# Pair sums of the expert search moved from the vector engine to GpSimd, curve rows moved to the scalar engine, earlier row fetches, and re-spaced loads on the sync queue

A Trainium2 kernel in raw Bass, reviewed for correctness before it was run.

## The reference

~~~python
import math
import jax, jax.numpy as jnp
from jax import lax
import numpy as np
D_MODEL = 1024
BATCH = 1
SEQ = 128
DEPTH = 1
DEC_BATCH = 1
DEC_SEQ = 512
PAST_LEN = 128
GRID_W = 64
N_DIFF_HEADS = 4
DIFF_HEAD_DIM = 64
ATT_WIDTH = N_DIFF_HEADS * 2 * DIFF_HEAD_DIM
N_FOURIER_GROUPS = 4
FOURIER_GROUP_DIM = 128
FOURIER_WIDTH = N_FOURIER_GROUPS * FOURIER_GROUP_DIM
MIX_WIDTH = ATT_WIDTH + FOURIER_WIDTH
IN_WIDTH = 3 * ATT_WIDTH + FOURIER_WIDTH
ROPE_BASE = 10000.0
Q_BLOCK = 128
N_PEER_HEADS = 8
PEER_KEY_DIM = 256
N_KEYS = 128
N_EXPERTS = N_KEYS * N_KEYS
PEER_TOPK = 16
TOKEN_BLOCK = 128
EPS = 1e-6
kernel_name = "hybrid_diffattn_fnet_peer_dit_step"
def rmsnorm(x, g):
    x32 = x.astype(jnp.float32)
    y = x32 * lax.rsqrt(jnp.mean(x32 * x32, axis=-1, keepdims=True) + EPS)
    return y.astype(x.dtype) * g
def modulation(cond, w_mod, b_mod):
    m = jax.nn.silu(cond) @ w_mod + b_mod
    return jnp.split(m[..., None, :], 6, axis=-1)
def axial_rope(n_tok):
    rows = n_tok // GRID_W
    row = jnp.repeat(jnp.arange(rows), GRID_W).astype(jnp.float32)
    col = jnp.tile(jnp.arange(GRID_W), rows).astype(jnp.float32)
    nf = DIFF_HEAD_DIM // 4
    inv = ROPE_BASE ** (-jnp.arange(nf, dtype=jnp.float32) / nf)
    ar = row[:, None] * inv
    ac = col[:, None] * inv
    ang = jnp.concatenate([ar, ar, ac, ac], axis=-1)
    return jnp.cos(ang)[:, None, None, :], jnp.sin(ang)[:, None, None, :]
def apply_rope(x, cos, sin):
    a, b, c, d = jnp.split(x, 4, axis=-1)
    rot = jnp.concatenate([-b, a, -d, c], axis=-1)
    return (x.astype(jnp.float32) * cos + rot.astype(jnp.float32) * sin).astype(x.dtype)
def split_in(h, w_in):
    B, S, _ = h.shape
    z = h @ w_in
    q = z[..., :ATT_WIDTH].reshape(B, S, N_DIFF_HEADS, 2, DIFF_HEAD_DIM)
    k = z[..., ATT_WIDTH:2 * ATT_WIDTH].reshape(B, S, N_DIFF_HEADS, 2, DIFF_HEAD_DIM)
    v = z[..., 2 * ATT_WIDTH:3 * ATT_WIDTH].reshape(B, S, N_DIFF_HEADS, 2 * DIFF_HEAD_DIM)
    f = z[..., 3 * ATT_WIDTH:]
    return q, k, v, f
def diff_lambda(lq1, lk1, lq2, lk2, lam_init):
    return (jnp.exp(jnp.sum((lq1 * lk1).astype(jnp.float32)))
            - jnp.exp(jnp.sum((lq2 * lk2).astype(jnp.float32))) + lam_init)
def diff_attention(q, k, v, lam):
    B, Sq, H, _, d = q.shape
    nb = Sq // Q_BLOCK
    scale = d ** -0.5
    qb = q.reshape(B, nb, Q_BLOCK, H, 2, d).swapaxes(0, 1)
    def block(qblk):
        s = jnp.einsum('bqhmd,bkhmd->mbhqk', qblk, k).astype(jnp.float32) * scale
        p = jax.nn.softmax(s, axis=-1)
        w = p[0] - lam * p[1]
        return jnp.einsum('bhqk,bkhe->bqhe', w.astype(v.dtype), v)
    o = lax.map(block, qb)
    return o.swapaxes(0, 1).reshape(B, Sq, H, 2 * d)
def fourier_mix(f, w_f):
    B, S, _ = f.shape
    fg = f.reshape(B, S, N_FOURIER_GROUPS, FOURIER_GROUP_DIM).astype(jnp.float32)
    spec = jnp.fft.fft2(fg, axes=(1, 3), norm='ortho').real.astype(f.dtype)
    return jnp.einsum('bsgc,gce->bsge', spec, w_f).reshape(B, S, FOURIER_WIDTH)
def mixer_merge(att, four, subln_g, lam_init, w_out):
    B, S = att.shape[:2]
    a = rmsnorm(att, subln_g) * (1.0 - lam_init)
    m = jnp.concatenate([a.reshape(B, S, ATT_WIDTH), four], axis=-1)
    return m @ w_out
def peer(h, w_query, sub_keys, expert_u, expert_v):
    B, S, D = h.shape
    T = B * S
    hf = h.reshape(T, D)
    q = (hf @ w_query).reshape(T, N_PEER_HEADS, 2, PEER_KEY_DIM // 2)
    s = jnp.einsum('thpk,hpnk->thpn', q, sub_keys)
    s1, i1 = lax.top_k(s[:, :, 0], PEER_TOPK)
    s2, i2 = lax.top_k(s[:, :, 1], PEER_TOPK)
    cand = (s1[..., :, None] + s2[..., None, :]).reshape(T, N_PEER_HEADS, PEER_TOPK * PEER_TOPK)
    cand_idx = (i1[..., :, None] * N_KEYS + i2[..., None, :]).reshape(T, N_PEER_HEADS, PEER_TOPK * PEER_TOPK)
    top_s, pos = lax.top_k(cand, PEER_TOPK)
    idx = jnp.take_along_axis(cand_idx, pos, axis=-1)
    g = jax.nn.softmax(top_s.astype(jnp.float32), axis=-1).astype(h.dtype)
    nb = T // TOKEN_BLOCK
    nk = N_PEER_HEADS * PEER_TOPK
    hb = hf.reshape(nb, TOKEN_BLOCK, D)
    ib = idx.reshape(nb, TOKEN_BLOCK, nk)
    gb = g.reshape(nb, TOKEN_BLOCK, nk)
    def block(args):
        hx, ix, gx = args
        a = jax.nn.gelu(jnp.einsum('tkd,td->tk', expert_u[ix], hx), approximate=False)
        return jnp.einsum('tk,tkd->td', gx * a, expert_v[ix])
    out = lax.map(block, (hb, ib, gb))
    return out.reshape(B, S, D)
def setup_inputs(seed: int = 0) -> dict:
    key = jax.random.key(seed)
    ks = jax.random.split(key, 24)
    f32 = jnp.float32
    nrm = lambda k, shp, sc: jax.random.normal(k, shp, f32) * sc
    D = D_MODEL
    cshape = (DEC_BATCH, DEPTH, PAST_LEN, N_DIFF_HEADS, 2 * DIFF_HEAD_DIM)
    return {
        "x_prompt": nrm(ks[0], (BATCH, SEQ, D), 1.0),
        "x_sample": nrm(ks[1], (DEC_BATCH, DEC_SEQ, D), 1.0),
        "cache_k": nrm(ks[2], cshape, 1.0),
        "cache_v": nrm(ks[3], cshape, 1.0),
        "c": nrm(ks[4], (DEC_BATCH, D), 1.0),
        "c_ctx": nrm(ks[5], (D,), 1.0),
        "w_mod": nrm(ks[6], (DEPTH, D, 6 * D), D ** -0.5),
        "b_mod": nrm(ks[7], (DEPTH, 6 * D), 0.01),
        "norm1_g": 1.0 + nrm(ks[8], (DEPTH, D), 0.05),
        "w_in": nrm(ks[9], (DEPTH, D, IN_WIDTH), D ** -0.5),
        "lam_q1": nrm(ks[10], (DEPTH, DIFF_HEAD_DIM), 0.1),
        "lam_k1": nrm(ks[11], (DEPTH, DIFF_HEAD_DIM), 0.1),
        "lam_q2": nrm(ks[12], (DEPTH, DIFF_HEAD_DIM), 0.1),
        "lam_k2": nrm(ks[13], (DEPTH, DIFF_HEAD_DIM), 0.1),
        "subln_g": 1.0 + nrm(ks[14], (DEPTH, 2 * DIFF_HEAD_DIM), 0.05),
        "w_fourier": nrm(ks[15], (DEPTH, N_FOURIER_GROUPS, FOURIER_GROUP_DIM, FOURIER_GROUP_DIM), FOURIER_GROUP_DIM ** -0.5),
        "w_out": nrm(ks[16], (DEPTH, MIX_WIDTH, D), MIX_WIDTH ** -0.5),
        "norm2_g": 1.0 + nrm(ks[17], (DEPTH, D), 0.05),
        "w_query": nrm(ks[18], (DEPTH, D, N_PEER_HEADS * PEER_KEY_DIM), D ** -0.5),
        "sub_keys": nrm(ks[19], (DEPTH, N_PEER_HEADS, 2, N_KEYS, PEER_KEY_DIM // 2), (PEER_KEY_DIM // 2) ** -0.5),
        "expert_u": nrm(ks[20], (DEPTH, N_EXPERTS, D), D ** -0.5),
        "expert_v": nrm(ks[21], (DEPTH, N_EXPERTS, D), 0.5),
        "final_g": 1.0 + nrm(ks[22], (D,), 0.05),
    }
def reference(x_prompt, x_sample, cache_k, cache_v, c, c_ctx, w_mod, b_mod, norm1_g, w_in,
              lam_q1, lam_k1, lam_q2, lam_k2, subln_g, w_fourier, w_out, norm2_g,
              w_query, sub_keys, expert_u, expert_v, final_g):
    B, S, _ = x_prompt.shape
    Bd, Sd, _ = x_sample.shape
    P = cache_k.shape[2]
    cos, sin = axial_rope(Sd)
    xp, xs = x_prompt, x_sample
    new_k, new_v = [], []
    for l in range(DEPTH):
        lam_init = 0.8 - 0.6 * math.exp(-0.3 * l)
        lam = diff_lambda(lam_q1[l], lam_k1[l], lam_q2[l], lam_k2[l], lam_init)
        sh1, sc1, g1, sh2, sc2, g2 = modulation(c_ctx, w_mod[l], b_mod[l])
        h = rmsnorm(xp, norm1_g[l]) * (1 + sc1) + sh1
        q, k, v, f = split_in(h, w_in[l])
        att = diff_attention(q, k, v, lam)
        four = fourier_mix(f, w_fourier[l])
        xp = xp + g1 * mixer_merge(att, four, subln_g[l], lam_init, w_out[l])
        h2 = rmsnorm(xp, norm2_g[l]) * (1 + sc2) + sh2
        xp = xp + g2 * peer(h2, w_query[l], sub_keys[l], expert_u[l], expert_v[l])
        new_k.append(k.reshape(B, S, N_DIFF_HEADS, 2 * DIFF_HEAD_DIM))
        new_v.append(v)
        sh1, sc1, g1, sh2, sc2, g2 = modulation(c, w_mod[l], b_mod[l])
        h = rmsnorm(xs, norm1_g[l]) * (1 + sc1) + sh1
        q, k, v, f = split_in(h, w_in[l])
        q = apply_rope(q, cos, sin)
        k = apply_rope(k, cos, sin)
        ck = cache_k[:, l].reshape(Bd, P, N_DIFF_HEADS, 2, DIFF_HEAD_DIM)
        k_all = jnp.concatenate([ck, k], axis=1)
        v_all = jnp.concatenate([cache_v[:, l], v], axis=1)
        att = diff_attention(q, k_all, v_all, lam)
        four = fourier_mix(f, w_fourier[l])
        xs = xs + g1 * mixer_merge(att, four, subln_g[l], lam_init, w_out[l])
        h2 = rmsnorm(xs, norm2_g[l]) * (1 + sc2) + sh2
        xs = xs + g2 * peer(h2, w_query[l], sub_keys[l], expert_u[l], expert_v[l])
    y_prompt = rmsnorm(xp, final_g)
    y_sample = rmsnorm(xs, final_g)
    state_k = jnp.stack(new_k, axis=1)
    state_v = jnp.stack(new_v, axis=1)
    return (y_prompt, y_sample, state_k, state_v)
_drawn_inputs = setup_inputs
def setup_inputs(seed=0):
    import zlib
    import numpy as np
    out = dict(_drawn_inputs(seed))
    spreads = {}
    factors = {'lam_q1': 5.712}
    for name, (base, spread) in spreads.items():
        noise = np.random.default_rng([zlib.crc32(name.encode()), seed]).standard_normal(out[name].shape)
        drawn = base * np.exp(spread * noise) if base else spread * noise
        out[name] = __import__('jax').numpy.asarray(drawn.astype(out[name].dtype))
    for name, factor in factors.items():
        out[name] = (out[name] * factor).astype(out[name].dtype)
    return out
~~~

## The kernel before

This version passed the check below.

Parts that the change does not touch are left out, as marked.

~~~python
import math
from contextlib import ExitStack
import numpy as np
import concourse.bass as bass
from concourse import mybir
ds = bass.ds
P = 128
D = 1024
KD = D // P
NBLK = 5
NSMP = 4
H = 4
DH = 64
NC = 512
HC = NC // 2
MOD_CH = 12
MOD_FIRST = 6
IN_CH = 4
OUT_CH = 2
KEYS_S = 640
PH = 8
TOPK = 16
NCAND = 80
NKEY = 128
SLOTS = PH * TOPK
LAM_INIT = 0.8 - 0.6 * math.exp(-0.3 * 0)
EPS = 1e-6
NEG = -3.0e38
WRING = 3
NB1 = NKEY
NDEN = 3
TD = NDEN * P
PAIRS = NB1 // 2
SPARSE = (4, 0)
RPB = 4
RR = 8
SEG = NB1 // 4
ORDER = (1, 2, 3, 4, 0)
FIN = (4, 0, 1, 2, 3)
QUAD = 4
QUADS = P // QUAD
HALFQ = QUADS // 2
HT2 = NBLK * P // 2
QJOBS = PH * 4
GROUPS = PH * NBLK // 2
SPAN = 32
SPANQ = SPAN // QUAD
GCUT = (0, 8, PAIRS)
TWICE = PAIRS // 2
HB = P // 2
LR, RR1 = 4, 4
AIDED = RR1 - 1
# ... lines 53 to 105 left out
def program(nc, xall, condT, w_mod, b_mod, norm1_g, w_in, lam4, subln_g, w_fourier, w_out, norm2_g,
# ... lines 107 to 109 left out
    ALU, ACT, AX = mybir.AluOpType, mybir.ActivationFunctionType, mybir.AxisListType
    B1, B2 = Banks(_phase1_jobs(), 8), Banks(_phase2_jobs(), 8)
    ctx = ExitStack()
    with ctx:
        def sb(name, shape, dt=f32):
            return ctx.enter_context(nc.sbuf_tensor(name, shape, dt))
        def sem(name):
            return ctx.enter_context(nc.semaphore(name))
# ... lines 118 to 137 left out
        ARENA = 51200
        with ExitStack() as over:
            def laid(name, shape, dt):
                return over.enter_context(nc.sbuf_tensor(name, shape, dt))
# ... lines 142 to 160 left out
        with nc.sbuf_tensor("arena_w", [P, ARENA - WO], f32) as arena_w:
            pass
        def cutout(lo, n, rows=slice(0, P)):
            return arena[rows, lo:lo + n] if lo < WO else arena_w[rows, lo - WO:lo - WO + n]
        X = cutout(XO, 5120).rearrange("p (b d) -> p b d", b=NBLK)
# ... lines 166 to 175 left out
        M = cutout(MO, 6144).rearrange("p (c w d) -> p c w d", c=2, w=3)
# ... lines 177 to 183 left out
        lhs1 = [cutout(lo + w * 512, 512).rearrange("p (t n) -> p t n", t=QUAD)
                for lo in (WO + 16384, CO + 12288) for w in range(2)]
        rhs1 = [cutout(CO + 13312 + w * 512, 512).rearrange("p (t n) -> p t n", t=QUAD) for w in range(2)] + [rhs_more[:, :, :],
                cutout(BO + 3072, 512).rearrange("p (t n) -> p t n", t=QUAD)]
        onehot = cutout(BO + 4096, 1024).bitcast(bf16).rearrange("p (j s) -> p j s", j=TOPK)
        besti = cutout(XO, 1280).bitcast(u32).rearrange("p (b h w j) -> p b h w j", b=NBLK, h=PH, w=2)
        best = cutout(XO + 1280, 640).rearrange("p (r b h w j) -> p r b h w j", r=2, b=NBLK, h=2, w=2)
        top = cutout(XO + 1920, 640).rearrange("p (b h j) -> p b h j", b=NBLK, h=PH)
        pos = cutout(XO + 2560, 640).bitcast(u32).rearrange("p (b h j) -> p b h j", b=NBLK, h=PH)
        cand = cutout(XO + 3200, 2 * NCAND).rearrange("p (h n) -> p h n", h=2)
        cand2 = cutout(XO + 3360, 2 * NCAND).rearrange("p (h n) -> p h n", h=2)
        rest = cutout(XO + 3520, 512).rearrange("p (i j n) -> p i j n", i=2, j=2)
        idxf = cutout(XO + 3520, 128).bitcast(bf16).rearrange("p (w j h) -> p w j h", h=PH, w=2)
        ranks = cutout(XO + 3648, 128).bitcast(bf16).rearrange("p (w n) -> p w n", w=2)
        far, rowf, colf, lowf = [cutout(XO + lo, 64).bitcast(bf16) for lo in (3776, 3840, 3904, 3968)]
        posb = cutout(XO + 4032, 128).bitcast(u32).rearrange("p (h j) -> p h j", h=PH)
        selT = cutout(XO + 4160, 512).rearrange("p (i j t) -> p i j t", i=2, j=2)
        key2 = cutout(XO + 4672, 192).bitcast(bf16).rearrange("p (c n) -> p c n", c=3)
        identb = cutout(XO + 4864, 64).bitcast(bf16)
# ... lines 203 to 217 left out
        XF = late[:, 0:NBLK * D].rearrange("p (b d) -> p b d", b=NBLK)
# ... lines 219 to 238 left out
        V = creg[:, 5632:8704].rearrange("p (b n) -> p b n", b=6)
# ... lines 240 to 244 left out
        F = creg[:, 9984:12544].rearrange("p (b n) -> p b n", b=NBLK)
# ... lines 246 to 251 left out
        x1_d = nc.dram_tensor("x1_scratch", (NBLK * P, D), f32, kind="Internal").ap()
        gates_d = nc.dram_tensor("gates_scratch", (PAIRS, P, 2 * NDEN, 2, HB), f32, kind="Internal").ap()
        ps = ctx.enter_context(nc.psum_tensor("ps", [P, 8, NC], f32))
# ... lines 255 to 267 left out
        s_scores = sem("s_scores"); s_amax = sem("s_amax"); s_exp = sem("s_exp"); s_w = sem("s_w")
        s_wT = sem("s_wT"); s_wTc = sem("s_wTc"); s_pv = sem("s_pv"); s_praw = sem("s_praw"); s_asq = sem("s_asq"); s_avar = sem("s_avar")
        s_arstd = sem("s_arstd"); s_att = sem("s_att"); s_attT = sem("s_attT"); s_mix = sem("s_mix")
        s_fill2 = sem("s_fill2"); s_h2hi = sem("s_h2hi"); s_dve2 = sem("s_dve2")
        s_qhi = sem("s_qhi"); s_qlo = sem("s_qlo"); s_qlop = sem("s_qlop"); s_qfill = sem("s_qfill"); s_qev = sem("s_qev"); s_score = sem("s_score"); s_taken = sem("s_taken")
        s_x1 = sem("s_x1"); s_sq2 = sem("s_sq2"); s_var2 = sem("s_var2"); s_rstd2 = sem("s_rstd2"); s_h2 = sem("s_h2")
        s_top = sem("s_top"); s_gexp = sem("s_gexp"); s_idx = sem("s_idx"); s_gate = sem("s_gate")
        s_staged = sem("s_staged"); s_ix = sem("s_ix")
        s_spill = sem("s_spill"); s_xf = sem("s_xf")
        s_selT = sem("s_selT"); s_selfill = sem("s_selfill"); s_diff = sem("s_diff"); s_key2 = sem("s_key2"); s_stackfill = sem("s_stackfill"); s_stack = sem("s_stack"); s_curve = sem("s_curve"); s_tab = sem("s_tab"); s_lhs1 = sem("s_lhs1"); s_rhs1 = sem("s_rhs1"); s_rhs1p = sem("s_rhs1p")
        s_gq = sem("s_gq"); s_gev = sem("s_gev"); s_gout = [sem(f"s_gout{i}") for i in range(2)]
        s_gpart = [sem(f"s_gpart{i}") for i in range(len(GCUT) - 1)]; s_acc0 = sem("s_acc0")
        s_uin = [sem(f"s_uin{i}") for i in range(2)]
        s_vin = [sem(f"s_vin{i}") for i in range(2)]
        s_gin = [sem(f"s_gin{i}") for i in range(2)]
        s_uhi = sem("s_uhi"); s_ulo = sem("s_ulo"); s_vhi = sem("s_vhi"); s_vlo = sem("s_vlo")
        s_a = sem("s_a"); s_ge = sem("s_ge"); s_c = sem("s_c"); s_chi = sem("s_chi"); s_clo = sem("s_clo")
        s_v = sem("s_v")
        s_row = [sem(f"s_row{i}") for i in range(RR)]
# ... lines 287 to 289 left out
        CHUNK = chunk_order()
        DFT_C = MOD_CH + IN_CH
        OUT_C = DFT_C + 1
        CHUNKS = OUT_C + OUT_CH
        IN_ORDER = {"k": 0, "q": 1, "v": 2, "f": 3}
        IN_COL = {"q": 0, "k": 1, "v": 2, "f": 3}
# ... lines 296 to 303 left out
        UNITS = [(b, h) for b in range(NBLK) for h in range(H)]
# ... lines 305 to 308 left out
        def _(sp):
# ... lines 310 to 334 left out
            for b in range(NBLK):
                sp.wait_ge(s_x1, 2 * (b + 1))
                sp.dma_start(x1_d[b * P:(b + 1) * P, :], X[:, b]).then_inc(s_spill, 16)
            sp.wait_ge(s_fill2, B2.pos[("merge", 4, 1)] + 1)
            sp.dma_start(wq_in[1], w_query_v[:, :, NC:2 * NC]).then_inc(s_wq[1], 16)
# ... lines 340 to 351 left out
            def load_u(n, r):
                sp.dma_start(U_in[:, r], u_block(n)).then_inc(s_uin[r], 16)
            def load_v(n, r):
                sp.dma_start(V_in[:, r], v_block(n)).then_inc(s_vin[r], 16)
            def load_gates(i, g):
# ... lines 357 to 361 left out
            for b in range(1, NDEN + 1):
                for half in range(2):
                    sp.wait_ge(s_gev, QUADS * (b - 1) + QUADS // 2 * (half + 1))
                    to = gates_d[:, :, 2 * (b - 1) + half].rearrange("m p e t -> p m (e t)")
                    held = gbuf[:, half].rearrange("p (m e) t -> p m (e t)", e=2)
                    if b < NDEN or half == 0:
                        sp.dma_start(to, held).then_inc(s_gout[half], 16)
                        if b == NDEN:
                            for n in range(2, 4):
                                sp.wait_ge(s_ulo, n - 1)
                                load_u(n, n % 2)
                            sp.wait_ge(s_vlo, 1)
                            load_v(2, 0)
                        continue
                    for r in range(len(GCUT) - 1):
                        pairs = slice(GCUT[r], GCUT[r + 1])
                        sp.dma_start(to[:, pairs], held[:, pairs]).then_inc(s_gpart[r], 16)
            sp.wait_ge(s_vlo, 2)
            load_v(3, 1)
            for part in s_gpart:
                sp.wait_ge(part, 16)
            def load_pair(i, g):
                for j in range(2):
                    n = i * 2 + j
                    sp.wait_ge(s_ulo, n - 1)
                    load_u(n, j)
                    sp.wait_ge(s_vlo, n - 1)
                    load_v(n, j)
                    if j == 0:
                        sp.wait_ge(s_c, n - 2)
                        load_gates(i, g)
            with sp.Fori(1, TWICE // 4) as i:
                for g in range(2):
                    load_pair(i * 2 + g, g)
            sp.wait_ge(s_spill, 16 * NBLK)
            for b in range(NBLK):
                sp.dma_start(XF[:, b], x1_d[b * P:(b + 1) * P, :]).then_inc(s_xf, 16)
            sp.dma_start(fing, final_g.unsqueeze(0).broadcast_to([P, D])).then_inc(s_fing, 16)
            with sp.Fori(TWICE // 4, TWICE) as i:
                for g in range(2):
                    load_pair(i * 2 + g, g)
            for n, b in enumerate(FIN):
                sp.wait_ge(s_y, n + 1)
                sp.dma_start(y[b * P:(b + 1) * P, :], XF[:, b]).then_inc(s_out, 16)
            sp.wait_ge(s_out, 16 * (NBLK + 2))
        @block.gpsimd
        def _(pool):
            pool.iota(iota[:, :], pattern=[[1, NKEY]], base=0, channel_multiplier=0,
                      allow_small_or_imprecise_dtypes=True).then_inc(s_setp, 1)
            pool.memset(powe[:, :], -0.5).then_inc(s_setp, 1)
            pool.wait_ge(s_setp, 2)
# ... lines 413 to 432 left out
            for b in range(NBLK):
                pool.wait_ge(s_var2, b + 1)
                pool.tensor_tensor(rstd[:, b:b + 1], ss[:, b:b + 1], powe[:, 0:1], ALU.pow).then_inc(s_rstd2, 1)
            def stage_rows(k, i, g, count):
                at = (2 * i + g) * RR
                src = idx[:, k, at:at + RR] if isinstance(i, int) else idx[:, k, ds(at, RR)]
                pool.tensor_copy(idxn[:, g, :], src).then_inc(s_ix, 1)
                pool.wait_ge(s_ix, 2 * i + g + count + 1)
                pool.sem_inc(s_staged, 1)
            def fetch(table, i, g, count, row, first):
                if first and row == 0:
                    pool.wait_ge(s_gout[0], 16 * NDEN)
                if first and row == 6:
                    pool.wait_ge(s_gq, QUADS * NDEN)
                if first and row == 7:
                    pool.wait_ge(s_gate, NBLK)
                if not first and row % 2 == 0:
                    pool.wait_ge(s_used, ((2 * i + g + count) * RR + row) - RR + 2)
                    pool.sem_inc(s_staged, 1)
                pool.indirect_dma_start(
                    out=rowr[row], out_offset=None, in_=table,
                    in_offset=bass.IndirectOffsetOnAxis(ap=idxn[:, g, row:row + 1], axis=0)
                ).then_inc(s_row[row], 16)
            def sixteen(table, k, i, count, first=False):
                for g in range(2):
                    stage_rows(k, i, g, count)
                    for row in range(RR):
                        fetch(table, i, g, count, row, first and g == 0)
            def gate_rows(b, p):
                q = (b - 1) * QUADS + p
                if p == AIDED:
                    pool.wait_ge(s_selT, b)
                if q >= RR1:
                    pool.wait_ge(s_gq, q - RR1 + 1)
                for t in range(QUAD):
                    at = p * QUAD + t
                    ins = pool.tensor_scalar(rhs1[AIDED][:, t, :], iota[:, :], selT[:, b % 2, 0, at:at + 1],
                                             selT[:, b % 2, 1, at:at + 1], ALU.is_equal, ALU.mult)
                ins.then_inc(s_rhs1p, 1)
            pool.wait_ge(s_mix, NBLK)
            pool.tensor_scalar(slope, iota[:, :], -2.0, None, ALU.mult).then_inc(s_tab, 1)
            pool.tensor_tensor(n2, iota[:, :], iota[:, :], ALU.mult).then_inc(s_tab, 1)
            pool.wait_ge(s_tab, 2)
            pool.tensor_copy(n2high, n2).then_inc(s_tab, 1)
            pool.wait_ge(s_tab, 3)
            pool.tensor_tensor(n2low, n2, n2high, ALU.subtract).then_inc(s_tab, 1)
            pool.tensor_scalar(n2top, n2high, ident[:, 96:97], None, ALU.mult).then_inc(s_tab, 1)
            pool.wait_ge(s_tab, 5)
            pool.tensor_scalar(n2low, n2low, ident[:, 97:98], None, ALU.mult).then_inc(s_tab, 1)
            pool.wait_ge(s_tab, 6)
            pool.tensor_tensor(n2rows, n2top, n2low, ALU.add).then_inc(s_tab, 1)
            pool.wait_ge(s_tab, 7)
            pool.wait_ge(s_qfill, 8)
            def token_of(lo):
                return ident[lo:lo + SPAN, lo:lo + SPAN].rearrange("p (q t) -> p q t", q=SPANQ).unsqueeze(3).broadcast_to(
                    [SPAN, SPANQ, QUAD, NKEY])
            def by_key(t):
                return t.unsqueeze(1).unsqueeze(1).broadcast_to([SPAN, SPANQ, QUAD, NKEY])
            for ci in (2, 3):
                for k in range(KD):
                    pool.wait_ge(s_qhi, KD * ci + k + 1)
                    pool.tensor_tensor(wq_lo[ci][:, k, :], wq_in[ci][:, k, :], wq_hi[ci][:, k, :].bitcast(f32),
                                       ALU.subtract).then_inc(s_qlop, 1)
                pool.wait_ge(s_qlop, KD * (ci - 1))
                if ci == 2:
                    pool.tensor_tensor(curve[0:32], token_of(0), by_key(slope[0:32]), ALU.mult).then_inc(s_curve, 1)
                    pool.wait_ge(s_curve, 1)
            for i, lo in enumerate((32, 64)):
                pool.tensor_copy(curve[lo:lo + SPAN], token_of(lo)).then_inc(s_curve, 1)
                pool.wait_ge(s_curve, 2 + i)
            pool.tensor_copy(curve[96:128], by_key(n2rows[96:128])).then_inc(s_curve, 1)
            pool.wait_ge(s_curve, 4)
            pool.wait_ge(s_qfill, 24)
            pool.memset(stack[96:128], 1.0).then_inc(s_curve, 1)
            pool.wait_ge(s_curve, 5)
            for b in range(1, NDEN + 1):
                for p in range(AIDED, QUADS, RR1):
                    gate_rows(b, p)
            pool.wait_ge(s_idx, 1)
            sixteen(expert_u, 0, 0, 0, True)
            pool.memset(cutout(XO, 2 * D), 0.0).then_inc(s_acc0, 1)
            with pool.Fori(1, SLOTS // 16) as i:
                sixteen(expert_u, 0, i, 0)
            pool.wait_ge(s_idx, 2)
            for n, (table, k) in enumerate(((expert_u, 1), (expert_v, 0), (expert_v, 1))):
                with pool.Fori(0, SLOTS // 16) as i:
                    sixteen(table, k, i, (n + 1) * SLOTS // RR)
            for n, b in enumerate(FIN):
                pool.wait_ge(s_var3, n + 1)
                pool.tensor_tensor(rstd[:, b:b + 1], ss[:, b:b + 1], powe[:, 0:1], ALU.pow).then_inc(s_rstd3, 1)
        @block.scalar
        def _(act):
            act.dma_start(cond[:, :, :], condT).then_inc(s_cond, 16)
            act.dma_start(bmod, b_mod).then_inc(s_bmod, 16)
            act.dma_start(ident[:, :], ident_d).then_inc(s_const, 16)
            act.dma_start(lamv[:, :, :], lam4.unsqueeze(0).broadcast_to([P, 4, DH])).then_inc(s_const, 16)
            act.dma_start(gsub[:, :], subln_g.unsqueeze(1)).then_inc(s_const, 16)
            act.dma_start(gbc[:, 0, :], norm1_g.unsqueeze(0).broadcast_to([P, D])).then_inc(s_gbc, 16)
            act.dma_start(gbc[:, 1, :], norm2_g.unsqueeze(0).broadcast_to([P, D])).then_inc(s_gbc, 16)
            act.dma_start(ktc, cache_k).then_inc(s_kc, 16)
            act.wait_ge(s_cond, 16)
            act.wait_ge(s_set, 1)
            act.activation(sig, cond[:, :, :], ACT.Exp, scale=-1.0).then_inc(s_exps, 1)
            act.wait_ge(s_lamsum, 1)
            act.activation(lam[:, 2:4], lam[:, 0:2], ACT.Exp).then_inc(s_lamexp, 1)
# ... lines 538 to 557 left out
            def heads_out(name, dst):
                act.activation(dst, bank1(*name).rearrange("p (h t) -> p h t", h=H), ACT.Copy,
                               scale=DH ** -0.5 if name[1] == "q" else 1.0).then_inc(s_act1, 1)
            heads_out(("keyT", "cache"), kT[:, :, P:2 * P])
            def weights_high(ci):
# ... lines 563 to 674 left out
            def att_out(b):
                act.wait_ge(s_attT, b + 1)
                act.activation(mixT[:, 0:4, b * P:(b + 1) * P], ps[:, 7, :].rearrange("p (h t) -> p h t", h=H),
                               ACT.Copy, scale=lam[:, 7:8]).then_inc(s_mix, 1)
            act.wait_ge(s_lam, 1)
            act.wait_ge(s_bc, 4 * MOD_CH)
# ... lines 681 to 719 left out
            turned_high(4)
            for m in range(QJOBS):
                h, z_, w = m // 4, m // 2 % 2, m % 2
                act.wait_ge(s_qfill, m + 1)
                if h >= 2:
                    act.wait_ge(s_score, NBLK * (h - 1))
                act.copy(qT2[:, h % 2, w, z_ * HT2:(z_ + 1) * HT2], ps[:, 4 + m % 4, 0:HT2]).then_inc(s_qev, 1)
                if m % 8 < 4 and m < 24:
                    query_high(m // 8 + 1, range(m % 8 * 2, m % 8 * 2 + 2))
            def one_hot(q):
                act.wait_ge(s_diff, q + 1)
                if q >= LR:
                    act.wait_ge(s_gq, q - LR + 1)
                act.activation(lhs1[q % LR], ps[:, 6 + q % 2, :].rearrange("p (t n) -> p t n", t=QUAD),
                               ACT.Relu, bias=1.0, scale=-1.0).then_inc(s_lhs1, 1)
            def stack_out(b):
                act.wait_ge(s_stackfill, b)
                act.copy(stack[0:96, b % 2], ps[0:96, 1, :].rearrange("p (g n) -> p g n", g=4)).then_inc(s_stack, 1)
            def sel_out(b):
                act.wait_ge(s_selfill, b)
                act.copy(selT[:, b % 2], ps[:, 0, 0:2 * P].rearrange("p (w t) -> p w t", w=2)).then_inc(s_selT, 1)
            def share_exps(n):
                act.wait_ge(s_top, n + 1)
                act.activation(top[:, n], top[:, n], ACT.Exp).then_inc(s_gexp, 1)
            def split_u(n, r, k):
                act.wait_ge(s_uin[r], 16 * k)
                act.copy(U_hi[:, r], U_in[:, r]).then_inc(s_uhi, 1)
            def split_v(n, r, k, first):
                act.wait_ge(s_vin[r], 16 * k)
                if not first:
# ... lines 750 to 756 left out
            for q in range(NDEN * QUADS):
# ... lines 758 to 762 left out
                act.copy(gbuf[:, p // HALFQ, :, at:at + QUAD],
                         ps[:, 2 + q % 4, :].rearrange("p (t n) -> p n t", t=QUAD)).then_inc(s_gev, 1)
                if q + LR - 1 < NDEN * QUADS:
                    one_hot(q + LR - 1)
# ... lines 767 to 778 left out
            share_exps(NDEN + 1)
            def experts(i, first, last):
                for j in range(2):
                    n = i * 2 + j
# ... lines 783 to 792 left out
            def dots_gelu(k):
                act.wait_ge(s_used, (k + 1) * SLOTS)
                act.activation(dots[:, k, :], dots[:, k, :], ACT.Gelu).then_inc(s_gelu, 1)
            act.wait_ge(s_gout[0], 16 * NDEN)
            act.wait_ge(s_gout[1], 16 * (NDEN - 1))
            act.wait_ge(s_gpart[0], 16)
            for g in range(2):
                act.dma_start(gate_in[:, g], gates_d[g].rearrange("p c e t -> p (c e t)")).then_inc(s_gin[g], 16)
# ... lines 801 to 820 left out
        def _(dve):
# ... lines 822 to 975 left out
            def att_norm(b):
                dve.wait_ge(s_arstd, b + 1)
                a = att[b % 2].rearrange("p (h e) -> p h e", h=H)
                dve.tensor_tensor(a, a, ss4[:, 1, :].unsqueeze(2).broadcast_to([P, H, P]), ALU.mult).then_inc(s_att, 1)
            neg_max(0)
            for i in range(len(UNITS) + 5):
# ... lines 982 to 995 left out
            def make_h2(b):
                c = min(b, 1)
                dve.wait_ge(s_sq2, b + 1)
                dve.tensor_scalar(ss[:, b:b + 1], ss[:, b:b + 1], 1.0 / D, EPS, ALU.mult, ALU.add).then_inc(s_var2, 1)
                dve.wait_ge(s_rstd2, b + 1)
                link(dve.scalar_tensor_tensor(out=H2[b], in0=X[:, b], scalar=rstd[:, b:b + 1],
                                              in1=M[:, c, SC2, :], op0=ALU.mult, op1=ALU.mult))
                dve.tensor_tensor(H2[b], H2[b], M[:, c, SH2, :], ALU.add).then_inc(s_h2, 1)
            def merge(b, half):
                c = min(b, 1)
# ... lines 1006 to 1010 left out
                dve.wait_ge(s_dve2, B2.emptied(B2.pos[("merge", b, half)])[1])
                dve.tensor_tensor(X[:, b, cols], X[:, b, cols], H2[b][:, cols], ALU.add).then_inc(s_x1, 1)
            def turned_low(b):
                for half in range(2):
                    dve.wait_ge(s_h2hi, 2 * b + half + 1)
                    at = (slice(None), slice(4 * half, 4 * half + 4), slice(b * P, (b + 1) * P))
                    dve.tensor_tensor(hT_lo[at], bank2("h2T", b, half).rearrange("p (k t) -> p k t", k=4),
                                      hT_hi[at].bitcast(f32), ALU.subtract).then_inc(s_dve2, 1)
            def query_low(ci, ks):
                for k in ks:
                    dve.wait_ge(s_qhi, KD * ci + k + 1)
# ... lines 1022 to 1045 left out
            turned_low(4)
            def note(ins):
                steps[0] += 1
                ins.then_inc(s_step, 1)
                return steps[0]
            quads = [0]
            def gate_quads(b, count):
                for _ in range(count if b else 0):
                    gate_rows(b, quads[0] % QUADS)
                    quads[0] += 2 if quads[0] % RR1 == AIDED - 1 else 1
            made = [0, 0]
            def pair_sums(n, g):
                b2 = best[:, g % 2, n]
                dve.tensor_tensor(cand[:, :, 0:16], b2[:, :, 0, 0:1].broadcast_to([P, 2, 16]), b2[:, :, 1, :], ALU.add)
                dve.tensor_tensor(cand[:, :, 72:80], b2[:, :, 0, 8:16], b2[:, :, 1, 0:1].broadcast_to([P, 2, 8]), ALU.add)
                made[0] = made[1] = note(dve.tensor_tensor(
                    cand[:, :, 16:72].rearrange("p h (i j) -> p h i j", i=7),
                    b2[:, :, 0, 1:8].unsqueeze(3).broadcast_to([P, 2, 7, 8]),
                    b2[:, :, 1, 0:8].unsqueeze(2).broadcast_to([P, 2, 7, 8]), ALU.add))
            def pair_first(n, g):
                for hh in range(2):
                    dve.wait_ge(s_step, made[hh])
                    made[hh] = note(dve.max(top[:, n, 2 * g + hh, 0:8], cand[:, hh, :]))
            def pair_rest(n, g):
                for hh in range(2):
                    dve.wait_ge(s_step, made[hh])
                    made[hh] = note(dve.match_replace(cand2[:, hh, :], top[:, n, 2 * g + hh, 0:8], cand[:, hh, :], NEG))
                for hh in range(2):
                    dve.max_index(pos[:, n, 2 * g + hh, 0:8], top[:, n, 2 * g + hh, 0:8], cand[:, hh, :])
            def pair_second(n, g):
                for hh in range(2):
                    dve.wait_ge(s_step, made[hh])
                    made[hh] = note(dve.max(top[:, n, 2 * g + hh, 8:16], cand2[:, hh, :]))
            def pair_last(n, g):
                for hh in range(2):
                    dve.wait_ge(s_step, made[hh])
                    made[hh] = note(dve.max_index(pos[:, n, 2 * g + hh, 8:16], top[:, n, 2 * g + hh, 8:16], cand2[:, hh, :]))
            def key_tops(i, paired):
                chains = [(c, w) for c in (2 * i, 2 * i + 1) for w in range(2)]
                def at(c, w):
                    h, n = c // NBLK, c % NBLK
                    return (best[:, h // 2 % 2, n, h % 2, w, :], besti[:, n, h, w, :], rest[:, c % 2, w, :],
                            ps[:, c % 4, w * NKEY:(w + 1) * NKEY])
                done = []
                for c, w in chains:
                    if w == 0:
                        dve.wait_ge(s_score, c + 1)
                    values, _, _, bank = at(c, w)
                    done.append(note(dve.max(values[:, 0:8], bank)))
                if paired:
                    pair_sums(*paired)
                for k, (c, w) in enumerate(chains):
                    values, _, others, bank = at(c, w)
                    dve.wait_ge(s_step, done[k])
                    done[k] = note(dve.match_replace(others, values[:, 0:8], bank, NEG))
                for c, w in chains:
                    values, places_, _, bank = at(c, w)
                    ins = dve.max_index(places_[:, 0:8], values[:, 0:8], bank)
                    if w:
                        ins.then_inc(s_taken, 1)
                if paired:
                    pair_first(*paired)
                for k, (c, w) in enumerate(chains):
                    values, _, others, _ = at(c, w)
                    dve.wait_ge(s_step, done[k])
                    done[k] = note(dve.max(values[:, 8:16], others))
                if paired:
                    pair_rest(*paired)
                for k, (c, w) in enumerate(chains):
                    values, places_, others, _ = at(c, w)
                    dve.wait_ge(s_step, done[k])
                    done[k] = note(dve.max_index(places_[:, 8:16], values[:, 8:16], others))
                if paired:
                    pair_second(*paired)
                    pair_last(*paired)
            def select(n, bd=0, share=(0, 0, 0, 0)):
                b = ORDER[n]
                link(dve.tensor_copy(gsum[:, 1, :], top[:, n, :, 0]))
                dve.tensor_tensor(top[:, n], top[:, n],
                                  gsum[:, 1, :].unsqueeze(2).broadcast_to([P, PH, TOPK]),
                                  ALU.subtract).then_inc(s_top, 1)
# ... lines 1127 to 1136 left out
                if n:
                    dve.wait_ge(s_selfill, min(n, NDEN))
                for w in range(2):
                    gate_quads(bd, share[2 * w])
# ... lines 1141 to 1150 left out
                if n < NDEN:
                    dve.tensor_copy(key2[:, 0, :], sel[:, 1, :])
                    link(dve.tensor_tensor(square, sel[:, 1, :], sel[:, 1, :], ALU.mult))
                    link(dve.tensor_copy(key2[:, 1, :], square))
                    dve.tensor_tensor(key2[:, 2, :], square, key2[:, 1, :], ALU.subtract).then_inc(s_key2, 1)
                if b in SPARSE:
                    dve.scalar_tensor_tensor(out=idx[:, SPARSE.index(b), :], in0=sel[:, 0, :], scalar=float(NKEY), in1=sel[:, 1, :],
                                             op0=ALU.mult, op1=ALU.add).then_inc(s_idx, 1)
            def gate_weights(n):
                b = ORDER[n]
# ... lines 1161 to 1163 left out
                dve.tensor_tensor(gates[:, min(b, 1), :].rearrange("p (h j) -> p h j", h=PH), top[:, n],
                                  gsum[:, 0, :].unsqueeze(2).broadcast_to([P, PH, TOPK]), ALU.mult).then_inc(s_gate, 1)
            def gate_rows(b, p):
                if p == 0:
                    dve.wait_ge(s_selT, b)
                q = (b - 1) * QUADS + p
                if q >= RR1:
                    dve.wait_ge(s_gq, q - RR1 + 1)
                for t in range(QUAD):
                    at = p * QUAD + t
                    ins = dve.tensor_scalar(rhs1[q % RR1][:, t, :], iota[:, :], selT[:, b % 2, 0, at:at + 1],
                                            selT[:, b % 2, 1, at:at + 1], ALU.is_equal, ALU.mult)
                ins.then_inc(s_rhs1, 1)
            def choose(n, bd, pairs_share, select_share, weights_share):
                pair_sums(n, 3)
# ... lines 1179 to 1183 left out
                pair_last(n, 3)
                dve.wait_ge(s_step, made[1])
                select(n, bd, (select_share,) * 4)
                gate_quads(bd, weights_share[0])
# ... lines 1188 to 1192 left out
            def split_v(n, r):
                dve.wait_ge(s_vhi, n + 1)
                dve.tensor_tensor(V_lo[r], V_in[:, r].rearrange("p (k n) -> p k n", k=KD), V_hi[r].bitcast(f32),
                                  ALU.subtract).then_inc(s_vlo, 1)
            dve.wait_ge(s_out, 32)
            dve.wait_ge(s_spill, 16 * NBLK)
# ... lines 1199 to 1298 left out
        def _(pe):
# ... lines 1300 to 1535 left out
            def query(m):
# ... lines 1537 to 1543 left out
                for k in range(KD):
                    if m % 8 == 0 and ci < 2:
                        pe.wait_ge(s_qlo, KD * ci + k + 1)
                    elif m % 8 == 0:
                        pe.wait_ge(s_qlop, KD * (ci - 2) + k + 1)
                    last = products3(ps[:, 4 + m % 4, 0:HT2], wq_hi[ci][:, k, cols], wq_lo[ci][:, k, cols],
                                     hT_hi[:, k, tok], hT_lo[:, k, tok], k == 0, k == KD - 1)
# ... lines 1551 to 1563 left out
            def stack_fill(b):
                pe.wait_ge(s_key2, b)
                if b > 1:
                    pe.wait_ge(s_stack, b - 1)
                for g in range(4):
                    for c in range(3):
                        last = nc.tensor.matmul(ps[SPAN * c:SPAN * c + SPAN, 1, g * P:(g + 1) * P],
                                                identb[:, SPAN * g:SPAN * g + SPAN], key2[:, c, :], start=True, stop=True)
                last.then_inc(s_stackfill, 1)
            def selT_fill(b):
                pe.wait_ge(s_gate, b)
                if b > 1:
                    pe.wait_ge(s_selT, b - 1)
                for w, src in enumerate((sel[:, 0, :], gates[:, 1, :])):
                    last = nc.tensor.transpose(ps[:, 0, w * P:(w + 1) * P], src, ident[:, :])
                last.then_inc(s_selfill, 1)
            def differences(q):
                b, p = q // QUADS + 1, q % QUADS
                if p == 0:
                    pe.wait_ge(s_stack, b)
                if q >= 2:
                    pe.wait_ge(s_lhs1, q - 1)
                nc.tensor.matmul(ps[:, 6 + q % 2, :], stack[:, b % 2, p // SPANQ, :],
                                 curve[:, p % SPANQ].rearrange("p t n -> p (t n)"), start=True, stop=True).then_inc(s_diff, 1)
            def dense_gates(q):
                pe.wait_ge(s_lhs1, q + 1)
                if q % RR1 == AIDED:
                    pe.wait_ge(s_rhs1p, q // RR1 + 1)
                else:
                    pe.wait_ge(s_rhs1, q // RR1 * AIDED + q % RR1 + 1)
                if q >= 4:
                    pe.wait_ge(s_gev, q - 3)
                for t in range(QUAD):
                    last = nc.tensor.matmul(ps[:, 2 + q % 4, t * P:(t + 1) * P], lhs1[q % LR][:, t, :],
                                            rhs1[q % RR1][:, t, :], start=True, stop=True)
                last.then_inc(s_gq, 1)
            pe.wait_ge(s_qev, QJOBS)
            pe.wait_ge(s_taken, PH * NBLK)
            pe.wait_ge(s_curve, 5)
            stack_fill(1)
            selT_fill(1)
            for q in range(LR - 1):
                differences(q)
            for q in range(NDEN * QUADS):
                dense_gates(q)
                if q + LR - 1 < NDEN * QUADS:
                    differences(q + LR - 1)
                if q % QUADS == 24 and q // QUADS + 1 < NDEN:
                    stack_fill(q // QUADS + 2)
                if q % QUADS == 27 and q // QUADS + 1 < NDEN:
                    selT_fill(q // QUADS + 2)
            def scores_u(n, j, first):
                pe.wait_ge(s_ulo, n + 1)
                if not first:
# ... lines 1618 to 1622 left out
            def sums_v(n, j, start, stop):
                pe.wait_ge(s_clo, n + 1)
                pe.wait_ge(s_vlo, n + 1)
                for b in range(NDEN):
                    tok = slice(b * P, (b + 1) * P)
# ... lines 1628 to 1631 left out
                last.then_inc(s_v, 1)
            def experts(i, first, last):
                for j in range(2):
                    n = i * 2 + j
# ... lines 1636 to 1638 left out
            scores_u(0, 0, True)
            pe.wait_ge(s_gev, QUADS * NDEN)
            experts(0, True, False)
            experts(1, False, False)
# ... lines 1643 to 1666 left out
def kernel(**inputs):
# ... lines 1668 to 1687 left out
    args = [nc.dram_tensor(f"in_{k}", v.shape, f32, kind="ExternalInput").ap() for k, v in arrays.items()]
    outs = {"y": (NBLK * P, D), "state_k": (P, NC), "state_v": (P, NC)}
    args += [nc.dram_tensor(f"out_{k}", s, f32, kind="ExternalOutput").ap() for k, s in outs.items()]
# ... lines 1691 to 1696 left out
~~~

## The change

The change takes work off the vector engine during the expert top-k search. GpSimd now forms the candidate sums into a ring of two `cand` buffers, handed over through `s_best`, `s_sums` and `s_paired`. The first 32 rows of `curve` are built by scalar-engine copies between query evacuations, so GpSimd has room for the sums. The first sparse expert rows are fetched while the last dense block's one-hot rows are still being made. The sync queue starts streaming gate pairs once the first part is stored and spreads the `XF` reloads over the expert loop.

~~~diff
--- before.py
+++ after.py
@@ -189,9 +189,9 @@
         besti = cutout(XO, 1280).bitcast(u32).rearrange("p (b h w j) -> p b h w j", b=NBLK, h=PH, w=2)
         best = cutout(XO + 1280, 640).rearrange("p (r b h w j) -> p r b h w j", r=2, b=NBLK, h=2, w=2)
         top = cutout(XO + 1920, 640).rearrange("p (b h j) -> p b h j", b=NBLK, h=PH)
         pos = cutout(XO + 2560, 640).bitcast(u32).rearrange("p (b h j) -> p b h j", b=NBLK, h=PH)
-        cand = cutout(XO + 3200, 2 * NCAND).rearrange("p (h n) -> p h n", h=2)
+        cand = [cutout(lo, 2 * NCAND).rearrange("p (h n) -> p h n", h=2) for lo in (XO + 3200, XO + 4928)]
         cand2 = cutout(XO + 3360, 2 * NCAND).rearrange("p (h n) -> p h n", h=2)
         rest = cutout(XO + 3520, 512).rearrange("p (i j n) -> p i j n", i=2, j=2)
         idxf = cutout(XO + 3520, 128).bitcast(bf16).rearrange("p (w j h) -> p w j h", h=PH, w=2)
         ranks = cutout(XO + 3648, 128).bitcast(bf16).rearrange("p (w n) -> p w n", w=2)
@@ -273,9 +273,9 @@
         s_x1 = sem("s_x1"); s_sq2 = sem("s_sq2"); s_var2 = sem("s_var2"); s_rstd2 = sem("s_rstd2"); s_h2 = sem("s_h2")
         s_top = sem("s_top"); s_gexp = sem("s_gexp"); s_idx = sem("s_idx"); s_gate = sem("s_gate")
         s_staged = sem("s_staged"); s_ix = sem("s_ix")
         s_spill = sem("s_spill"); s_xf = sem("s_xf")
-        s_selT = sem("s_selT"); s_selfill = sem("s_selfill"); s_diff = sem("s_diff"); s_key2 = sem("s_key2"); s_stackfill = sem("s_stackfill"); s_stack = sem("s_stack"); s_curve = sem("s_curve"); s_tab = sem("s_tab"); s_lhs1 = sem("s_lhs1"); s_rhs1 = sem("s_rhs1"); s_rhs1p = sem("s_rhs1p")
+        s_selT = sem("s_selT"); s_selfill = sem("s_selfill"); s_diff = sem("s_diff"); s_key2 = sem("s_key2"); s_stackfill = sem("s_stackfill"); s_stack = sem("s_stack"); s_curve = sem("s_curve"); s_tab = sem("s_tab"); s_slope = sem("s_slope"); s_best = sem("s_best"); s_sums = sem("s_sums"); s_paired = sem("s_paired"); s_lhs1 = sem("s_lhs1"); s_rhs1 = sem("s_rhs1"); s_rhs1p = sem("s_rhs1p")
         s_gq = sem("s_gq"); s_gev = sem("s_gev"); s_gout = [sem(f"s_gout{i}") for i in range(2)]
         s_gpart = [sem(f"s_gpart{i}") for i in range(len(GCUT) - 1)]; s_acc0 = sem("s_acc0")
         s_uin = [sem(f"s_uin{i}") for i in range(2)]
         s_vin = [sem(f"s_vin{i}") for i in range(2)]
@@ -375,12 +375,8 @@
                         continue
                     for r in range(len(GCUT) - 1):
                         pairs = slice(GCUT[r], GCUT[r + 1])
                         sp.dma_start(to[:, pairs], held[:, pairs]).then_inc(s_gpart[r], 16)
-            sp.wait_ge(s_vlo, 2)
-            load_v(3, 1)
-            for part in s_gpart:
-                sp.wait_ge(part, 16)
             def load_pair(i, g):
                 for j in range(2):
                     n = i * 2 + j
                     sp.wait_ge(s_ulo, n - 1)
@@ -389,18 +385,26 @@
                     load_v(n, j)
                     if j == 0:
                         sp.wait_ge(s_c, n - 2)
                         load_gates(i, g)
-            with sp.Fori(1, TWICE // 4) as i:
-                for g in range(2):
-                    load_pair(i * 2 + g, g)
+            def load_pairs(lo, hi):
+                with sp.Fori(lo, hi) as i:
+                    for g in range(2):
+                        load_pair(i * 2 + g, g)
+            sp.wait_ge(s_vlo, 2)
+            load_v(3, 1)
+            sp.wait_ge(s_gpart[0], 16)
+            load_pairs(1, GCUT[1] // 2)
+            sp.wait_ge(s_gpart[1], 16)
             sp.wait_ge(s_spill, 16 * NBLK)
-            for b in range(NBLK):
-                sp.dma_start(XF[:, b], x1_d[b * P:(b + 1) * P, :]).then_inc(s_xf, 16)
-            sp.dma_start(fing, final_g.unsqueeze(0).broadcast_to([P, D])).then_inc(s_fing, 16)
-            with sp.Fori(TWICE // 4, TWICE) as i:
-                for g in range(2):
-                    load_pair(i * 2 + g, g)
+            at = [GCUT[1] // 2] + [2 * NBLK + 3 * b for b in range(NBLK + 1)] + [TWICE]
+            for b in range(NBLK + 1):
+                load_pairs(at[b], at[b + 1])
+                if b < NBLK:
+                    sp.dma_start(XF[:, b], x1_d[b * P:(b + 1) * P, :]).then_inc(s_xf, 16)
+                else:
+                    sp.dma_start(fing, final_g.unsqueeze(0).broadcast_to([P, D])).then_inc(s_fing, 16)
+            load_pairs(at[NBLK + 1], TWICE)
             for n, b in enumerate(FIN):
                 sp.wait_ge(s_y, n + 1)
                 sp.dma_start(y[b * P:(b + 1) * P, :], XF[:, b]).then_inc(s_out, 16)
             sp.wait_ge(s_out, 16 * (NBLK + 2))
@@ -452,13 +456,13 @@
                 pool.indirect_dma_start(
                     out=rowr[row], out_offset=None, in_=table,
                     in_offset=bass.IndirectOffsetOnAxis(ap=idxn[:, g, row:row + 1], axis=0)
                 ).then_inc(s_row[row], 16)
-            def sixteen(table, k, i, count, first=False):
+            def sixteen(table, k, i, count):
                 for g in range(2):
                     stage_rows(k, i, g, count)
                     for row in range(RR):
-                        fetch(table, i, g, count, row, first and g == 0)
+                        fetch(table, i, g, count, row, False)
             def gate_rows(b, p):
                 q = (b - 1) * QUADS + p
                 if p == AIDED:
                     pool.wait_ge(s_selT, b)
@@ -487,30 +491,63 @@
                 return ident[lo:lo + SPAN, lo:lo + SPAN].rearrange("p (q t) -> p q t", q=SPANQ).unsqueeze(3).broadcast_to(
                     [SPAN, SPANQ, QUAD, NKEY])
             def by_key(t):
                 return t.unsqueeze(1).unsqueeze(1).broadcast_to([SPAN, SPANQ, QUAD, NKEY])
-            for ci in (2, 3):
+            def pair_sums(k):
+                n, g = k % NBLK, k // NBLK
+                pool.wait_ge(s_best, NBLK * (g + 1))
+                if k >= 2:
+                    pool.wait_ge(s_paired, k - 1)
+                b2, to = best[:, g % 2, n], cand[k % 2]
+                pool.tensor_tensor(to[:, :, 0:16], b2[:, :, 0, 0:1].broadcast_to([P, 2, 16]), b2[:, :, 1, :], ALU.add)
+                pool.tensor_tensor(to[:, :, 72:80], b2[:, :, 0, 8:16], b2[:, :, 1, 0:1].broadcast_to([P, 2, 8]), ALU.add)
+                pool.tensor_tensor(to[:, :, 16:72].rearrange("p h (i j) -> p h i j", i=7),
+                                   b2[:, :, 0, 1:8].unsqueeze(3).broadcast_to([P, 2, 7, 8]),
+                                   b2[:, :, 1, 0:8].unsqueeze(2).broadcast_to([P, 2, 7, 8]), ALU.add).then_inc(s_sums, 1)
+            def query_low(ci):
                 for k in range(KD):
                     pool.wait_ge(s_qhi, KD * ci + k + 1)
                     pool.tensor_tensor(wq_lo[ci][:, k, :], wq_in[ci][:, k, :], wq_hi[ci][:, k, :].bitcast(f32),
                                        ALU.subtract).then_inc(s_qlop, 1)
-                pool.wait_ge(s_qlop, KD * (ci - 1))
-                if ci == 2:
-                    pool.tensor_tensor(curve[0:32], token_of(0), by_key(slope[0:32]), ALU.mult).then_inc(s_curve, 1)
-                    pool.wait_ge(s_curve, 1)
+            query_low(2)
+            for k in range(2):
+                pair_sums(k)
+            query_low(3)
+            for k in range(2, 8):
+                pair_sums(k)
+            pool.wait_ge(s_sums, 8)
+            pool.wait_ge(s_qlop, 2 * KD)
             for i, lo in enumerate((32, 64)):
                 pool.tensor_copy(curve[lo:lo + SPAN], token_of(lo)).then_inc(s_curve, 1)
-                pool.wait_ge(s_curve, 2 + i)
+                pool.wait_ge(s_curve, 1 + i)
+            pair_sums(8)
+            pool.wait_ge(s_sums, 9)
             pool.tensor_copy(curve[96:128], by_key(n2rows[96:128])).then_inc(s_curve, 1)
-            pool.wait_ge(s_curve, 4)
+            pool.wait_ge(s_curve, 3)
+            pair_sums(9)
+            pool.wait_ge(s_sums, 10)
             pool.wait_ge(s_qfill, 24)
             pool.memset(stack[96:128], 1.0).then_inc(s_curve, 1)
-            pool.wait_ge(s_curve, 5)
+            pool.wait_ge(s_curve, 4)
+            for k in range(10, 16):
+                pair_sums(k)
             for b in range(1, NDEN + 1):
+                pair_sums(3 * NBLK + b)
+                if b == NDEN:
+                    pair_sums(3 * NBLK + b + 1)
                 for p in range(AIDED, QUADS, RR1):
                     gate_rows(b, p)
-            pool.wait_ge(s_idx, 1)
-            sixteen(expert_u, 0, 0, 0, True)
+                    if b == NDEN and p == QUADS - 9:
+                        pool.wait_ge(s_idx, 1)
+                        stage_rows(0, 0, 0, 0)
+                    if b == NDEN and p in (QUADS - 9, QUADS - 5):
+                        for row in range(2):
+                            fetch(expert_u, 0, 0, 0, row + (p + 9 - QUADS) // 2, True)
+            for row in range(4, RR):
+                fetch(expert_u, 0, 0, 0, row, True)
+            stage_rows(0, 0, 1, 0)
+            for row in range(RR):
+                fetch(expert_u, 0, 1, 0, row, False)
             pool.memset(cutout(XO, 2 * D), 0.0).then_inc(s_acc0, 1)
             with pool.Fori(1, SLOTS // 16) as i:
                 sixteen(expert_u, 0, i, 0)
             pool.wait_ge(s_idx, 2)
@@ -725,8 +762,14 @@
                     act.wait_ge(s_score, NBLK * (h - 1))
                 act.copy(qT2[:, h % 2, w, z_ * HT2:(z_ + 1) * HT2], ps[:, 4 + m % 4, 0:HT2]).then_inc(s_qev, 1)
                 if m % 8 < 4 and m < 24:
                     query_high(m // 8 + 1, range(m % 8 * 2, m % 8 * 2 + 2))
+                if m == 8:
+                    act.wait_ge(s_tab, 1)
+                if 8 <= m < 24:
+                    for t in range(2 * (m - 8), 2 * (m - 8) + 2):
+                        act.activation(curve[0:SPAN, t // QUAD, t % QUAD], slope[0:SPAN], ACT.Copy,
+                                       scale=ident[0:SPAN, t:t + 1]).then_inc(s_slope, 1)
             def one_hot(q):
                 act.wait_ge(s_diff, q + 1)
                 if q >= LR:
                     act.wait_ge(s_gq, q - LR + 1)
@@ -1053,26 +1096,24 @@
                 for _ in range(count if b else 0):
                     gate_rows(b, quads[0] % QUADS)
                     quads[0] += 2 if quads[0] % RR1 == AIDED - 1 else 1
             made = [0, 0]
+            def sums_of(n, g):
+                return cand[(g * NBLK + n) % 2]
             def pair_sums(n, g):
-                b2 = best[:, g % 2, n]
-                dve.tensor_tensor(cand[:, :, 0:16], b2[:, :, 0, 0:1].broadcast_to([P, 2, 16]), b2[:, :, 1, :], ALU.add)
-                dve.tensor_tensor(cand[:, :, 72:80], b2[:, :, 0, 8:16], b2[:, :, 1, 0:1].broadcast_to([P, 2, 8]), ALU.add)
-                made[0] = made[1] = note(dve.tensor_tensor(
-                    cand[:, :, 16:72].rearrange("p h (i j) -> p h i j", i=7),
-                    b2[:, :, 0, 1:8].unsqueeze(3).broadcast_to([P, 2, 7, 8]),
-                    b2[:, :, 1, 0:8].unsqueeze(2).broadcast_to([P, 2, 7, 8]), ALU.add))
+                made[0] = made[1] = steps[0]
+                dve.wait_ge(s_sums, g * NBLK + n + 1)
             def pair_first(n, g):
                 for hh in range(2):
                     dve.wait_ge(s_step, made[hh])
-                    made[hh] = note(dve.max(top[:, n, 2 * g + hh, 0:8], cand[:, hh, :]))
+                    made[hh] = note(dve.max(top[:, n, 2 * g + hh, 0:8], sums_of(n, g)[:, hh, :]))
             def pair_rest(n, g):
                 for hh in range(2):
                     dve.wait_ge(s_step, made[hh])
-                    made[hh] = note(dve.match_replace(cand2[:, hh, :], top[:, n, 2 * g + hh, 0:8], cand[:, hh, :], NEG))
+                    made[hh] = note(dve.match_replace(cand2[:, hh, :], top[:, n, 2 * g + hh, 0:8], sums_of(n, g)[:, hh, :], NEG))
                 for hh in range(2):
-                    dve.max_index(pos[:, n, 2 * g + hh, 0:8], top[:, n, 2 * g + hh, 0:8], cand[:, hh, :])
+                    ins = dve.max_index(pos[:, n, 2 * g + hh, 0:8], top[:, n, 2 * g + hh, 0:8], sums_of(n, g)[:, hh, :])
+                ins.then_inc(s_paired, 1)
             def pair_second(n, g):
                 for hh in range(2):
                     dve.wait_ge(s_step, made[hh])
                     made[hh] = note(dve.max(top[:, n, 2 * g + hh, 8:16], cand2[:, hh, :]))
@@ -1091,10 +1132,8 @@
                     if w == 0:
                         dve.wait_ge(s_score, c + 1)
                     values, _, _, bank = at(c, w)
                     done.append(note(dve.max(values[:, 0:8], bank)))
-                if paired:
-                    pair_sums(*paired)
                 for k, (c, w) in enumerate(chains):
                     values, _, others, bank = at(c, w)
                     dve.wait_ge(s_step, done[k])
                     done[k] = note(dve.match_replace(others, values[:, 0:8], bank, NEG))
@@ -1103,8 +1142,9 @@
                     ins = dve.max_index(places_[:, 0:8], values[:, 0:8], bank)
                     if w:
                         ins.then_inc(s_taken, 1)
                 if paired:
+                    pair_sums(*paired)
                     pair_first(*paired)
                 for k, (c, w) in enumerate(chains):
                     values, _, others, _ = at(c, w)
                     dve.wait_ge(s_step, done[k])
@@ -1113,9 +1153,10 @@
                     pair_rest(*paired)
                 for k, (c, w) in enumerate(chains):
                     values, places_, others, _ = at(c, w)
                     dve.wait_ge(s_step, done[k])
-                    done[k] = note(dve.max_index(places_[:, 8:16], values[:, 8:16], others))
+                    ins = dve.max_index(places_[:, 8:16], values[:, 8:16], others)
+                ins.then_inc(s_best, 1)
                 if paired:
                     pair_second(*paired)
                     pair_last(*paired)
             def select(n, bd=0, share=(0, 0, 0, 0)):
@@ -1598,9 +1639,10 @@
                                             rhs1[q % RR1][:, t, :], start=True, stop=True)
                 last.then_inc(s_gq, 1)
             pe.wait_ge(s_qev, QJOBS)
             pe.wait_ge(s_taken, PH * NBLK)
-            pe.wait_ge(s_curve, 5)
+            pe.wait_ge(s_curve, 4)
+            pe.wait_ge(s_slope, SPAN)
             stack_fill(1)
             selT_fill(1)
             for q in range(LR - 1):
                 differences(q)
~~~

## The check

The check is the build for the chip, then a run in the instruction-level simulator with its race detector on. The run must end, and the outputs must be finite and agree with the reference within bounds. The ways it can end:

A. it passes
B. a data race: two accesses to the same memory (SBUF, PSUM or DRAM) that nothing orders, a PSUM bank conflict among them
C. a semaphore race: a wait that different increments can meet, or an increment or clear that is not ordered with a wait and can change what the wait sees
D. deadlock or hang: instructions wait on each other for ever, whether the build finds the cycle, the simulator stops, or the run times out
E. NaN or inf turns up in an output or on the way
F. wrong values: finite, but they differ from the reference by more than the check allows
G. a read of memory that was never written or still holds another tile's data, or an access out of bounds
H. the build refuses the kernel: no space, an operand or instruction that the hardware rules do not allow, or a check of the builder such as low-precision accumulation
I. the chip stops the program with an error

## The review, before the run

**`best`, vector engine to GpSimd.** `s_best` rises once per `key_tops`, on the last `max_index`. That instruction follows waits on every `max` that fills `values[:, 8:16]`. Group g covers heads 2g and 2g+1, so trips 5g to 5g+4, and `pool.wait_ge(s_best, NBLK * (g + 1))` is exact.
- Slot g%2 is rewritten from trip 5g+10. If trip i pairs group i//5-1, trip 5g+9 has already waited for `s_sums` 5g+5.
- The 15 pairs of groups 0–2 fit trips 5–19 exactly, which supports that schedule.

**`cand` ring.** GpSimd issues k = 0,1; 2–7; 8; 9; 10–15; 16; 17; 18,19. That is all twenty, in order. `wait_ge(s_paired, k - 1)` means pair k-2, the last user of `cand[k % 2]`, has finished its last read. The reader waits for `s_sums` g*5+n+1. Columns 0:16, 16:72 and 72:80 fill all 80. The fp32 adds are the same as before.

**Lost `s_step` increments.** The second `max_index` no longer notes a step. `besti` is read only after `wait_ge(s_step, made[1])` on a later instruction. Unmarked earlier `max_index` writes already relied on that order.

**Deadlock in the search.** The tight place is k=2, which sits behind `query_low(3)`.
- That call needs `s_qhi` 32, hence the scalar engine at m=19 and `s_score` 15.
- The vector engine stops in trip 7 on `s_sums` 3, but the wait now follows the `s_taken` increments, so 16 scores are released.
- With four score banks, c up to 19 can run. Head 4 is not needed before query 19, so the cycle does not close.

**Deadlock in the gates.**
- k=17 follows `gate_rows(1, 31)`, which waits for `s_gq` 28. Those quads belong to `choose(1)`.
- k=19 needs `s_paired` 18, reached in `choose(2)`.
- After p=23 GpSimd waits for `s_idx` 1, having supplied q=87. The vector engine's last quad, q=94, needs `s_gq` 91, so dense quads up to 90 and no aided quad beyond 87.
- Row 0 waits for `s_gout[0]` 48, hence `s_gev` 80, which is also reachable.

**Fetches.** `(p + 9 - QUADS) // 2` gives 0 at p=23 and 2 at p=27, so rows 0,1 then 2,3; rows 4–7 follow. The guards for rows 0, 6 and 7 remain. Increments of `s_staged` and `s_ix` match the old `sixteen`. Rows 0–3 keep the same `s_gout[0]` guard.

**`curve`.** m = 8..23 with two tokens each gives 32 `s_slope` increments, and the tensor engine waits for `SPAN`. `s_curve` falls from five to four on both sides. The first write follows `s_qfill` 9, stronger than GpSimd's `s_qfill` 8, and `s_tab` 1 covers `slope`. `Copy` with a per-partition scale is already used in `att_out`. GpSimd still waits when it changes partition ranges.

**Sync queue.** Trips 1–3 load pairs 2–7, all inside `GCUT` 0:8 and `s_gpart[0]`. Pair 8 onward follows `s_gpart[1]`. `at` is 4, 10, 13, 16, 19, 22, 25, 32, contiguous to `TWICE`. The other gate stores are ordered through `s_c`, whose first gates the scalar queue loaded after waiting on `s_gout`. `XF` loads come later than before and still follow `s_spill`.

**Least trust: placement.** The second `cand` is XO+4928 to 5088. It starts where `identb` ends and stays below 5120. `X` there is dead, since `s_best` follows the vector engine's `s_spill` wait. An omitted definition could share those columns. Likewise, if `curve` shared `wq_in[2]`, the scalar writes from m=8 would race `query_low(2)`. The old `s_qfill` 8 wait suggests the region frees at that point, and m=8 matches it.

Chances: A 76, B 10, C 2, D 5, E 1, F 3, G 1, H 2, I 0.

Forecast: A

## The result

The version passed the check. It also gave the right result on a Trainium2 chip.

## Which parts matter

Each of these was run through the same check:

- the change without its part at lines 379 to 456 (from `sp.wait_ge(s_vlo, 2)`) of the kernel before: passed the check

## Why

The check passed, so what follows is why the risky places hold in the printed code.

**The `cand` ring.** GpSimd writes `cand[k % 2]` and the vector engine reads it. The data is handed over by `dve.wait_ge(s_sums, g * NBLK + n + 1)`. The slot is handed back by `pool.wait_ge(s_paired, k - 1)`. `s_paired` rises once per pair, on the last `max_index` over the sums, so a count of k-1 means that pair k-2, the slot's previous user, has been read. With `k - 2` the sums could have been overwritten under their readers (not run).

**`best`.** `s_best` rises once per `key_tops`. A trip takes two of the 40 values of `c` and a group holds ten, so `NBLK * (g + 1)` is reached exactly when group g is complete. The slot is written again from trip 5g+10. The wait for `s_sums` comes before that, if pair k is taken in trip k+5. The loop that sets this schedule is left out.

**All twenty pairs.** GpSimd issues k = 0 to 15 before the gate loop, then 16, 17 and 18 at its three heads. `if b == NDEN` adds 19. Without that line, `choose` for the last block would wait for `s_sums` 20 for ever (not run).

**Fetches inside the gate loop.** When GpSimd stops for `s_idx` after p = 23 it has supplied q = 87. The vector engine's last quad, q = 94, waits for `s_gq` 91, which means dense quads 0 to 90, and the last aided one of these is 87. Row 0 waits for `s_gout[0]` at 48. This store follows `s_gev` 80, so it needs only quads up to 79. Row 6 waits for `s_gq` 96, which needs aided quad 95 at p = 31. It is fetched after the loop; fetched at p = 27, it would block its own supplier (not run). Row 7 still waits for `s_gate` before the `memset` clears `cutout(XO, 2 * D)`, where `best` and the first 128 columns of `top` lie.

**`curve`.** The scalar engine increments `s_slope` twice for each m from 8 to 23. That gives 32, which is `SPAN`. Four `s_curve` increments remain on GpSimd, and the tensor engine waits for 4. A leftover wait for 5 would have hung the tensor engine (not run). `act.wait_ge(s_tab, 1)` covers `slope` because `slope` is the first of the two GpSimd instructions that raise `s_tab` before GpSimd itself first waits on it. It therefore rests on those two finishing in order.

**The sync queue.** `load_pairs(1, 4)` loads pairs 2 to 7, inside the part that `s_gpart[0]` covers. Later pairs follow `s_gpart[1]`. The bounds 4, 10, 13, 16, 19, 22, 25, 32 leave no gap and no repeat. The run without the part that begins at `sp.wait_ge(s_vlo, 2)` also passed, so the other edits do not need this new load order.

**Numerics.** The sums are the same fp32 adds on the same operands.

**Not settled.** The placement of `curve` and of `wq_in[2]`, and the quad shares in `choose`, are in lines left out. That they cause no conflict rests on the pass and the chip run, not on the printed code. No run isolates any other part of the change.

## On a chip

This version also gave the right result on a Trainium2 chip, so nothing is left open for that run, though timing may differ elsewhere. The Trainium skill's "GPSIMD Engine Reference" says that consecutive GpSimd instructions are not a barrier between its eight cores. By the printed code, each GpSimd sum reads and writes the same partitions, so it does not lean on such a barrier.

## The review in hindsight

The forecast of A was right. The deciding steps were the ring count, "`wait_ge(s_paired, k - 1)` means pair k-2, the last user of `cand[k % 2]`, has finished its last read", and the stop after p = 23, where q = 94 needs `s_gq` 91 and aided quad 87 is already supplied.

One step kept a margin whose need the printed code does not settle. The review closed the search cycle with "the wait now follows the `s_taken` increments, so 16 scores are released". With the wait in its old place, `s_taken` would have stood at 14 in trip 7, and with four score banks that lets `c` up to 17 be scored. That covers the 15 scores that the scalar engine waits for, but whether the tensor engine scores `c` 18 or 19 before query 19 is in lines left out, so the step was right to count the later place of the wait.

The line "`s_tab` 1 covers `slope`" was right but did not mention that `n2` raises the same semaphore right behind it. The doubt about `curve` sharing `wq_in[2]` was fairly left open, since neither definition is printed.

## What to carry to other kernels

When a producer moves to another engine, count both directions of the handover: the wait for data, and the wait that frees a ring slot, which for a ring of two must cover the use two steps back. When an engine that supplies others gains a wait in the middle of its loop, list what it has already supplied at that point, and check that the awaited event needs nothing beyond it. When work splits over a second engine, recount the old semaphore and the new one at every consumer.
